# A change to a kernel

A Trainium2 kernel in Tile. Each change is traced through the code before it is run; then its result is given, and at the end why.

## The inputs

From the reference program:

~~~python
D_MODEL = 1024
BATCH = 1
SEQ = 512
DEPTH = 2
DEC_BATCH = 8
DEC_SEQ = 16
PAST_LEN = 128
CHUNK = 64
N_META = 16
D_MIX = D_MODEL
DQK = 64
DVA = 2 * DQK
W_A = D_MIX // 2
H_A = W_A // DVA
C_CONV = D_MIX // 4
CONV_W = 31
DK_C = 64
DV_C = 64
H_C = (D_MIX // 4) // DV_C
D_FF = 2816
FFN_CONV_W = 3
N_BUCKETS = 32
MAX_DIST = 128
Q_BLOCK = 128
REC_BLOCK = 16
EPS = 1e-6
NEG = -1e30
IN_SIZES = (H_A * 2 * DQK, H_A * 2 * DQK, W_A, 2 * C_CONV, H_C * DK_C, H_C * DV_C, H_C * DK_C, H_C * DV_C)
IN_COLS = sum(IN_SIZES)
kernel_name = "hymba_diffattn_conformer_hgrn2_stream"
_drawn_inputs = setup_inputs
def setup_inputs(seed: int = 0) -> dict:
    key = jax.random.key(seed)
    ks = jax.random.split(key, 40)
    def nrm(k, shape, s):
        return jax.random.normal(k, shape, jnp.float32) * s
    return {
        'x_prompt': nrm(ks[0], (BATCH, SEQ, D_MODEL), 1.0),
        'x_sample': nrm(ks[1], (DEC_BATCH, DEC_SEQ, D_MODEL), 1.0),
        'cache_k': nrm(ks[2], (DEPTH, DEC_BATCH, PAST_LEN, H_A, 2, DQK), 1.0),
        'cache_v': nrm(ks[3], (DEPTH, DEC_BATCH, PAST_LEN, H_A, DVA), 1.0),
        'state_conv': nrm(ks[4], (DEPTH, DEC_BATCH, CONV_W - 1, C_CONV), 0.5),
        'state_hgrn': nrm(ks[5], (DEPTH, DEC_BATCH, H_C, DK_C, DV_C), 0.3),
        'state_ffn': nrm(ks[6], (DEPTH, DEC_BATCH, FFN_CONV_W - 1, D_FF), 0.7),
        'meta_tokens': nrm(ks[7], (N_META, D_MODEL), 1.0),
        'rel_bias': nrm(ks[8], (N_BUCKETS, H_A), 0.5),
        'g_mix': 1.0 + nrm(ks[9], (DEPTH, D_MODEL), 0.02),
        'w_in': nrm(ks[10], (DEPTH, D_MODEL, IN_COLS), D_MODEL ** -0.5),
        'g_q': 1.0 + nrm(ks[11], (DEPTH, DQK), 0.02),
        'g_k': 1.0 + nrm(ks[12], (DEPTH, DQK), 0.02),
        'lam_q1': nrm(ks[13], (DEPTH, DQK), 0.1),
        'lam_k1': nrm(ks[14], (DEPTH, DQK), 0.1),
        'lam_q2': nrm(ks[15], (DEPTH, DQK), 0.1),
        'lam_k2': nrm(ks[16], (DEPTH, DQK), 0.1),
        'g_diff': 1.0 + nrm(ks[17], (DEPTH, W_A), 0.02),
        'conv_w': nrm(ks[18], (DEPTH, CONV_W, C_CONV), CONV_W ** -0.5),
        'conv_b': nrm(ks[19], (DEPTH, C_CONV), 0.02),
        'ln_g': 1.0 + nrm(ks[20], (DEPTH, C_CONV), 0.02),
        'ln_b': nrm(ks[21], (DEPTH, C_CONV), 0.02),
        'lb_logits': nrm(ks[22], (DEPTH, H_C * DK_C), 0.5),
        'g_hgrn': 1.0 + nrm(ks[23], (DEPTH, H_C * DV_C), 0.02),
        'w_out': nrm(ks[24], (DEPTH, D_MIX, D_MODEL), D_MIX ** -0.5),
        'g_ffn': 1.0 + nrm(ks[25], (DEPTH, D_MODEL), 0.02),
        'w_up': nrm(ks[26], (DEPTH, D_MODEL, 2 * D_FF), D_MODEL ** -0.5),
        'ffn_conv_w': nrm(ks[27], (DEPTH, FFN_CONV_W, D_FF), FFN_CONV_W ** -0.5),
        'ffn_conv_b': nrm(ks[28], (DEPTH, D_FF), 0.02),
        'w_down': nrm(ks[29], (DEPTH, D_FF, D_MODEL), D_FF ** -0.5),
        'g_final': 1.0 + nrm(ks[30], (D_MODEL,), 0.02),
    }
def setup_inputs(seed=0):
    import zlib
    import numpy as np
    out = dict(_drawn_inputs(seed))
    spreads = {}
    factors = {'g_q': 3.919,
     'g_k': 2.912,
     'g_diff': 4.077,
     'conv_b': 3.295,
     'ln_g': 6.049,
     'ln_b': 6.304,
     'g_hgrn': 7.573,
     'ffn_conv_b': 4.15,
     'g_final': 2.77}
    for name, (base, spread) in spreads.items():
        noise = np.random.default_rng([zlib.crc32(name.encode()), seed]).standard_normal(out[name].shape)
        drawn = base * np.exp(spread * noise) if base else spread * noise
        out[name] = __import__('jax').numpy.asarray(drawn.astype(out[name].dtype))
    for name, factor in factors.items():
        out[name] = (out[name] * factor).astype(out[name].dtype)
    return out
~~~

## The kernel

This version passes the check below. Parts that the changes do not touch are left out, as marked.

~~~python
import math
from contextlib import ExitStack
import numpy as np
import concourse.bass as bass
import concourse.tile as tile
from concourse import mybir
from concourse._compat import with_exitstack
F32 = mybir.dt.float32
F32R = mybir.dt.float32r
I32 = mybir.dt.int32
AF = mybir.ActivationFunctionType
ALU = mybir.AluOpType
AX = mybir.AxisListType
D = 1024
NM = 16
TP = 528
NS = 8
SL = 16
T = 656
HC = 328
PAST = 128
DFF = 2816
NFF = 22
CW = 31
EPS = 1e-6
NEG = -1e30
LS = 656
NSLOT = 57
NDMA = 12
TPS = 2
NU = 3
FE = 2
NR = 4
QES = (0, 0)
NPG = 2
PARTS = (((0, 4), (4, 6), (10, 6), (16, 6)), ((0, 6), (6, 6), (12, 6), (18, 4)))
DOWN = (((11, 4.7), (53, 5), (95, 4.7)), ((25, 5.2), (67, 5.2), (109, 3)))
SPLIT = ((3, 8, 24, 38, 49, 66, 83, 91, 108, 122, 133), (3, 8, 21, 50, 58, 63, 88, 98, 105, 126, 133))
FR = 15
BK = 24
ORDER = "k0 q0 v0 z0 i0 c0 b0 b1 a0 a1 z1 k1 v1 q1 i1 c1 k2 q2 v2 g1 g0 k3 q3 v3"
NW = 4
CA, CB, CC = ((0, 328), (328, 656)), ((12, 334), (334, 656)), ((16, 336), (336, 656))
NE = 7
WA = 2
CF = ((16, 400), (400, 656))
YP = ((1, 4), (1, 4))
LEVELS = (1, 2, 4, 8, 16, 32, 64)
KORD = [4, 5, 6, 7, 0, 1, 2, 3]
COLS, NCOL = {}, 0
# ... lines 51 to 55 left out
NGAIN = 52
def constants():
# ... lines 58 to 62 left out
    for h in LEVELS[1:]:
        s, j = idx[:, None], np.arange(64)[None, :]
        mk.append((s // (2 * h) == j // h) & (s % (2 * h) < h))
    cst["mk"] = np.concatenate(mk, axis=1)
    cst["sm"] = idx[:, None] // 16 == np.arange(8)[None, :]
# ... lines 68 to 81 left out
def pack(x):
    x = {k: np.asarray(v) for k, v in x.items()}
    cst, onehot = constants()
    def ch(a):
        return a.reshape(-1, 128).T
    small = dict(cst)
    for nm, src in (("g_mix", "g_mix"), ("g_ffn", "g_ffn"), ("g_fin", "g_final"), ("g_hgrn", "g_hgrn"), ("ln_g", "ln_g"),
                    ("g_diff", "g_diff"), ("ln_b", "ln_b"), ("conv_b", "conv_b"), ("lb", "lb_logits"),
                    ("ffn_b", "ffn_conv_b"), ("cvw", "conv_w"), ("fcw", "ffn_conv_w")):
        small[nm] = ch(x[src])
    small["g_q"] = np.concatenate([x["g_q"].T, x["g_q"].T])
    small["g_k"] = np.concatenate([x["g_k"].T, x["g_k"].T])
# ... lines 94 to 102 left out
    def blk(w, order=None):
        l, k, n = w.shape
        w = w.reshape(l, k // 128, 128, n // 128, 128)
        if order is not None:
            w = w[:, order]
        return w.transpose(0, 3, 2, 1, 4).reshape(l, n // 128, 128, k)
# ... lines 109 to 113 left out
OUTS = [("y", (8, 128, T - NM)), ("k", (2, 4, 128, T)), ("v", (2, 4, 128, T)), ("conv", (2, 2, 128, 270)),
        ("hgrn_p", (2, 2, 128, 64)), ("hgrn_s", (2, 2, 128, NS * 64)), ("ffn", (2, 128, NFF * 18))]
def unpack(r):
    y = r["y"].reshape(D, T - NM).T
    k = r["k"].transpose(0, 3, 1, 2).reshape(2, T, 4, 2, 64)
    v = r["v"].transpose(0, 3, 1, 2)
    conv = r["conv"].reshape(2, 256, 9, 30).transpose(0, 2, 3, 1)
    hp = r["hgrn_p"].reshape(2, 1, 4, 64, 64)
    hs = r["hgrn_s"].reshape(2, 4, 64, NS, 64).transpose(0, 3, 1, 2, 4)
    ffn = r["ffn"].reshape(2, 128, NFF, 9, 2).transpose(0, 3, 4, 2, 1).reshape(2, 9, 2, DFF)
    out = (y[:TP - NM].reshape(1, 512, D), y[TP - NM:].reshape(NS, SL, D),
           k[:, :TP].reshape(2, 1, TP, 4, 2, 64), v[:, :TP].reshape(2, 1, TP, 4, 128), conv[:, :1], hp, ffn[:, :1],
           k[:, TP:].reshape(2, NS, SL, 4, 2, 64), v[:, TP:].reshape(2, NS, SL, 4, 128), conv[:, 1:], hs, ffn[:, 1:])
    return tuple(np.ascontiguousarray(a) for a in out)
def dims(ap, *d, off=0):
    return bass.AP(ap.tensor, ap.offset + off, [list(ap.ap[0])] + [list(x) for x in d])
@with_exitstack
def trunk_kernel(ctx: ExitStack, tc: tile.TileContext, i: dict, o: dict, depth: int = 2):
    nc = tc.nc
    ctx.enter_context(nc.allow_non_contiguous_dma(reason="head and state slices"))
    const = ctx.enter_context(tc.tile_pool(name="const", bufs=1))
    wraw = ctx.enter_context(tc.tile_pool(name="wraw", bufs=NR))
    wsp = ctx.enter_context(tc.tile_pool(name="wsp", bufs=NW))
    wcb = ctx.enter_context(tc.tile_pool(name="wcb", bufs=NU))
    slots = ctx.enter_context(tc.tile_pool(name="slots", bufs=NSLOT))
    evs = ctx.enter_context(tc.tile_pool(name="evs", bufs=NE))
    small = ctx.enter_context(tc.tile_pool(name="small", bufs=8))
    psd = ctx.enter_context(tc.tile_pool(name="psd", bufs=3, space=bass.MemoryType.PSUM))
    psb = ctx.enter_context(tc.tile_pool(name="psb", bufs=5, space=bass.MemoryType.PSUM))
    V, A, G, PE = nc.vector, nc.scalar, nc.gpsimd, nc.tensor
    def S(name, dt=F32):
        return slots.tile([128, T], dt, tag="S", name=name)
    def SE(name):
        return evs.tile([128, 674], F32, tag="E", name=name)
    def PB(name):
        return psb.tile([128, 512], F32, tag="b", name=name)
    def PD(name):
        return psd.tile([128, 512], F32, tag="d", name=name)
    turn_ = {"n": 0}
    def PX(name):
        turn_["n"] += 1
        return (PD, PB, PB, PD, PB, PB, PD, PB)[turn_["n"] % 8](name)
    QE = [(A.copy, V.tensor_copy, G.tensor_copy)[n] for n in QES]
    HV = [slice(0, HC), slice(HC, T)]
    cst = const.tile([128, NCOL], F32, name="cst")
    xs = [S(f"x{m}") for m in range(8)]
    xdr = tc.dram_tile([8, 128, T], F32, name="x_scr")
    def sm_(name):
        c, w = COLS[name]
        return cst[:, c:c + w]
    ident, b64 = sm_("id"), sm_("b64")
    def mask(n):
        c = COLS["mk"][0] + (n - 1) * 64
        return cst[:, c:c + 64]
    onesd = const.tile([128, 3, 128], F32, name="onesd")
    for n, val in enumerate((1.0 / D, 1.0 / 128, 1.0 / 256)):
        G.memset(onesd[:, n], val)
    epsb = const.tile([128, 1], F32, name="epsb")
    G.memset(epsb, EPS)
    warm = const.tile([128, 1], F32, name="warm")
    A.activation(out=warm, in_=epsb, func=AF.Square)
# ... lines 175 to 177 left out
    V.tensor_scalar(out=gs, in0=gs, scalar1=-0.5, scalar2=None, op0=ALU.mult)
    def par(name, k):
        c = COLS[name][0] + k
        return cst[:, c:c + 1]
    cvw = sm_("cvw")
    fcw = sm_("fcw").rearrange("p (l n) -> p l n", l=2)
    neglam = const.tile([128, 2], F32, name="neglam")
    cvec = const.tile([128, 2], F32, name="cvec")
    lb = const.tile([128, 2, 2], F32, name="lb")
    omlb = const.tile([128, 2, 2], F32, name="omlb")
    gdl = const.tile([128, 8], F32, name="gdl")
    BS8 = const.tile([96, 4, 144], F32, name="BS8")
    scr = tc.dram_tile([4, 128, LS], F32, name="bias_scr")
    def setup():
# ... lines 192 to 199 left out
        lsum = const.tile([128, 2, 2], F32, name="lsum")
        V.tensor_reduce(out=lsum, in_=lprod, op=ALU.add, axis=AX.X)
        lexp = const.tile([128, 2, 2], F32, name="lexp")
        A.activation(out=lexp, in_=lsum, func=AF.Exp)
        V.tensor_tensor(out=neglam, in0=lexp[:, 1], in1=lexp[:, 0], op=ALU.subtract)
# ... lines 205 to 210 left out
        lbe = const.tile([128, 2, 2], F32, name="lbe")
        lbt = const.tile([128, 2], F32, name="lbt")
        lbl = sm_("lb").rearrange("p (l t) -> p l t", l=2)
        V.tensor_tensor(out=lbt, in0=lbl[:, 0], in1=lbl[:, 1], op=ALU.max)
        for l in range(2):
            V.tensor_tensor(out=lbe[:, l], in0=lbl[:, l], in1=lbt, op=ALU.subtract)
        A.activation(out=lbe, in_=lbe, func=AF.Exp)
        V.tensor_tensor(out=lbt, in0=lbe[:, 0], in1=lbe[:, 1], op=ALU.add)
        V.reciprocal(out=lbt, in_=lbt)
        V.memset(lb[:, 0], 0.0)
        V.tensor_tensor(out=lb[:, 1], in0=lbe[:, 1], in1=lbt, op=ALU.mult)
        V.tensor_scalar(out=omlb, in0=lb, scalar1=-1.0, scalar2=1.0, op0=ALU.mult, op1=ALU.add)
# ... lines 223 to 225 left out
        relb = const.tile([32, 4], F32, name="relb")
# ... lines 227 to 230 left out
        V.tensor_scalar(out=rb[:32, :512].rearrange("p (h n) -> p h n", h=4), in0=dims(relb, (1, 4), (0, 128)), scalar1=8.0,
                        scalar2=None, op0=ALU.mult)
        for h in range(4):
            fs = S(f"fs{h}")
            for c in range(2):
                ps = PB(f"bps{h}{c}")
                PE.matmul(ps[:, :HC], lhsT=rb[:32, h * 128:(h + 1) * 128], rhs=oh[:32, HV[c]], start=True, stop=True)
                A.copy(fs[:, HV[c]], ps[:, :HC])
            nc.sync.dma_start(out=scr[h], in_=fs[:, :LS])
        for s3 in range(3):
# ... lines 241 to 244 left out
    qx = [const.tile([128, 9, 2, 16], F32, name=f"qx{n}") for n in range(2)]
    for t in qx:
        G.memset(t, 0.0)
    GPW = 2 + TP + NS * 18
    def norm_r(ones, srcs, nm, cc=CA):
        r = S(f"r_{nm}")
        t = S(f"rt_{nm}")
        for c, (a, b) in enumerate(cc):
            ps = PB(f"np_{nm}{c}")
            n = b - a
            for j, s in enumerate(srcs):
                PE.matmul(ps[:, :n], lhsT=ones, rhs=s[:, a:b], start=j == 0, stop=j == len(srcs) - 1)
            A.activation(out=r[:, a:b], in_=ps[:, :n], func=AF.Abs_reciprocal_sqrt, bias=epsb, scale=1.0)
            A.activation(out=t[:, a:b], in_=r[:, a:b], func=AF.Square)
            V.scalar_tensor_tensor(out=t[:, a:b], in0=ps[:, :n], scalar=EPS, in1=t[:, a:b], op0=ALU.add, op1=ALU.mult)
        a, b = cc[0][0], cc[-1][1]
        V.scalar_tensor_tensor(out=r[:, a:b], in0=t[:, a:b], scalar=-3.0, in1=r[:, a:b], op0=ALU.add, op1=ALU.mult)
        return r
    start = {"on": False}
    def seq(ins):
        if start["on"]:
            tc.keep_in_program_order(ins)
            start[ins.ins.engine] = ins.ins
    def split(src, g, nm, a=0):
        hi = S(f"hi_{nm}", F32R)
        lo = S(f"lo_{nm}", F32R)
        if g is None:
            A.copy(hi[:, a:T], src[:, a:T])
            V.tensor_tensor(out=lo[:, a:T], in0=src[:, a:T], in1=hi[:, a:T].bitcast(F32), op=ALU.subtract)
        else:
            seq(A.activation(out=hi[:, a:T], in_=src[:, a:T], func=AF.Identity, scale=g))
            seq(V.scalar_tensor_tensor(out=lo[:, a:T], in0=src[:, a:T], scalar=g, in1=hi[:, a:T].bitcast(F32), op0=ALU.mult,
                                       op1=ALU.subtract))
        return hi, lo
    def w_load(w, k0, kt, parts=None):
        raw = wraw.tile([128, 8, 128], F32, tag="raw", name="raw")
        for a, b in parts or ((0, kt),):
            nc.sync.dma_start(out=raw[:, a:b], in_=w[:, (k0 + a) * 128:(k0 + b) * 128].rearrange("p (k n) -> p k n", n=128))
        return raw
    def unit_s(name):
        return S(name, F32R)[:, :512].rearrange("p (k n) -> p k n", n=128)
    def w_split(raw, kt, a=0, own=False):
        half = 4 if kt in (4, 8) else 3
        units = []
        while a < kt:
# ... lines 290 to 292 left out
            else:
                hi = wsp.tile([128, 4, 128], F32R, tag="whi", name="whi")
                lo = wsp.tile([128, 4, 128], F32R, tag="wlo", name="wlo")
            seq(A.copy(hi[:, :n], raw[:, a:a + n]))
            seq(V.tensor_tensor(out=lo[:, :n], in0=raw[:, a:a + n], in1=hi[:, :n].bitcast(F32), op=ALU.subtract))
            units += [(hi, lo, m) for m in range(n)]
            a += n
        return units
    def weights(w, k0, kt, own=False):
        return w_split(w_load(w, k0, kt), kt, 0, own)
    def mm3(ps, unit, rr, ab, first, last):
        whi, wlo, n = unit
        hi, lo = rr
        a, b = ab
        for j, (ww, r) in enumerate(((whi, hi), (whi, lo), (wlo, hi))):
            PE.matmul(ps[:, :b - a], lhsT=ww[:, n], rhs=r[:, a:b], start=first and j == 0, stop=last and j == 2)
    def gemm1(units, ks, rhs, nm, ab, P=PD):
        ps = P(f"d_{nm}")
        for k in range(len(ks)):
            mm3(ps, units[k], rhs[ks[k]], ab, k == 0, k == len(ks) - 1)
        return ps
    def gemm(units, ks, rhs, nm, cc=CA, P=PD):
        return [gemm1(units, ks, rhs, f"{c}_{nm}", cc[c], P) for c in range(2)]
    def gemm_group(unit_lists, ks, rhs, nm, cc=CA):
        ps = [[PD(f"e0_{nm}"), PD(f"e1_{nm}")], [PD(f"e2_{nm}"), PB(f"e3_{nm}")], [PB(f"e4_{nm}"), PB(f"e5_{nm}")]]
        last = len(ks) - 1
        for k in range(len(ks)):
            for m, units in enumerate(unit_lists):
                for c in range(2):
                    mm3(ps[m][c], units[k], rhs[ks[k]], cc[c], k == 0, k == last)
        return ps
    def evict_r(ps, r, nm):
        t = SE(nm)
        for c, (a, b) in enumerate(CA):
            V.tensor_tensor(out=t[:, a:b], in0=ps[c][:, :b - a], in1=r[:, a:b], op=ALU.mult)
        return t
    sq_acc = {}
    def sq_add(m, ab=(0, T), E=None):
        a, b = ab
        sq = S(f"sq{m}")
        seq(A.activation(out=sq[:, a:b], in_=xs[m][:, a:b], func=AF.Square))
        if m == 0:
            sq_acc["t"] = sq
        else:
            t = sq_acc["t"]
            seq((E or (V if m == 7 else G)).tensor_tensor(out=t[:, a:b], in0=t[:, a:b], in1=sq[:, a:b], op=ALU.add))
    def add_x(m, ps, cc=CA):
        for c, (a, b) in enumerate(cc):
            V.tensor_tensor(out=xs[m][:, a:b], in0=ps[c][:, :b - a], in1=xs[m][:, a:b], op=ALU.add)
    def x_out(m):
        nc.sync.dma_start(out=xdr[m], in_=xs[m][:, :T])
    def x_in(m, xsrc):
        xs[m] = S(f"x{m}")
        nc.sync.dma_start(out=xs[m][:, :T], in_=xsrc[m])
    def tok_major(src, nm):
        ps = PB(f"tm_{nm}")
        for j in range(4):
            PE.transpose(ps[:, j * 128:(j + 1) * 128], src[:, j * 128:(j + 1) * 128], ident)
        ps2 = PB(f"tm2_{nm}")
        PE.transpose(ps2[:, :128], src[:, 528:656], ident)
        PE.transpose(ps2[:16, 128:256], src[:, 512:528], ident)
        t = S(f"tok_{nm}")
        A.copy(t[:, :512], ps)
        A.copy(t[:, 512:640], ps2[:, :128])
        t2 = small.tile([16, 128], F32, tag="tok2", name="tok2", bufs=2)
        A.copy(t2, ps2[:16, 128:256])
        return t, t2
    def attention(l, h, got, mix):
        def norm_qk(e, nm, gn, sq):
            rr = norm_r(b64, [sq], f"{nm}n{l}{h}")
            V.scalar_tensor_tensor(out=e[:, :T], in0=e[:, :T], scalar=par(gn, l), in1=rr[:, :T], op0=ALU.mult, op1=ALU.mult)
        def square(e, nm):
            sq = S(f"{nm}sq{l}{h}")
            A.activation(out=sq[:, :T], in_=e[:, :T], func=AF.Square)
            return sq
        while ("k", h) not in got:
            yield
        k = got["k", h]
        E8 = S(f"E8{l}{h}")
        nc.sync.dma_start(out=E8[:, :TP], in_=bass.AP(scr.tensor, scr.offset + h * 128 * LS + 127, [[LS - 1, 128], [1, TP]]))
        G.memset(E8[0:64, 464:528], NEG)
        sq = square(k, "k")
        yield
        norm_qk(k, "k", "g_k", sq)
        while ("q", h) not in got:
            yield
        q = got["q", h]
        sq = square(q, "q")
        yield
        norm_qk(q, "q", "g_q", sq)
        nc.sync.dma_start(out=o["k"][l, h], in_=k[:, :T])
        while ("v", h) not in got:
            yield
        vt, vt2 = tok_major(got["v", h], f"v{l}{h}")
        nc.sync.dma_start(out=o["v"][l, h], in_=got["v", h][:, :T])
        oh_ = S(f"oh{l}{h}")
        P, AT = {}, {}
        def scores(t):
            nk = 144 + 128 * t
            q0 = 16 + 128 * t
            mx = small.tile([128, 4], F32, tag="mx", name="mx")
            sm = small.tile([128, 2], F32, tag="sm", name="sm")
            p = [S(f"p{c}_{l}{h}{t}") for c in range(2)]
            nn = 1 if t < 3 else 2
            w = nk // nn
            ps = PB(f"sc{l}{h}{t}") if t == 0 else None
            for c in range(2):
                for n in range(nn):
                    if t > 0:
                        ps, o0 = PB(f"sc{l}{h}{t}{c}{n}"), 0
                    else:
                        o0 = c * 256
                    PE.matmul(ps[:, o0:o0 + w], lhsT=q[64 * c:64 * c + 64, q0:q0 + 128],
                              rhs=k[64 * c:64 * c + 64, n * w:(n + 1) * w], start=True, stop=True)
                    V.tensor_tensor_reduce(out=p[c][:, n * w:(n + 1) * w], in0=ps[:, o0:o0 + w],
                                           in1=E8[:, TP - nk + n * w:TP - nk + (n + 1) * w], op0=ALU.add, op1=ALU.max,
                                           accum_out=mx[:, n * 2 + c:n * 2 + c + 1], scale=0.125, scalar=-3.0e38)
            if nn == 2:
                V.tensor_tensor(out=mx[:, 0:2], in0=mx[:, 0:2], in1=mx[:, 2:4], op=ALU.max)
            V.tensor_scalar(out=mx[:, 0:2], in0=mx[:, 0:2], scalar1=-1.0, scalar2=None, op0=ALU.mult)
            for c in range(2):
                A.activation(out=p[c][:, :nk], in_=p[c][:, :nk], func=AF.Exp, bias=mx[:, c:c + 1], scale=1.0,
                             accum_out=sm[:, c:c + 1])
            V.reciprocal(out=sm, in_=sm)
            V.tensor_tensor(out=sm[:, 1:2], in0=sm[:, 1:2], in1=neglam[:, l:l + 1], op=ALU.mult)
            G.tensor_scalar(out=p[0][:, :nk], in0=p[0][:, :nk], scalar1=sm[:, 0:1], scalar2=0.0, op0=ALU.mult, op1=ALU.add)
            V.scalar_tensor_tensor(out=p[0][:, :nk], in0=p[1][:, :nk], scalar=sm[:, 1:2], in1=p[0][:, :nk], op0=ALU.mult,
                                   op1=ALU.add)
            P[t] = p[0]
        def turn(t):
            nk = 144 + 128 * t
            p = P.pop(t)
            aT = S(f"aT{l}{h}{t}")
            ps = PB(f"aTp{l}{h}{t}")
            for j in range(t + 1):
                PE.transpose(ps[:, j * 128:(j + 1) * 128], p[:, j * 128:(j + 1) * 128], ident)
            ps2 = PB(f"aTq{l}{h}{t}")
            PE.transpose(ps2[:16, :128], p[:, nk - 16:nk], ident)
            A.copy(aT[:, :(t + 1) * 128], ps[:, :(t + 1) * 128])
            A.copy(aT[:16, 512:640], ps2[:16, :128])
            AT[t] = aT
        def pv(t):
            q0 = 16 + 128 * t
            aT = AT.pop(t)
            po = PB(f"po{l}{h}{t}")
            for j in range(t + 1):
                PE.matmul(po[:, :128], lhsT=vt[:, j * 128:(j + 1) * 128], rhs=aT[:, j * 128:(j + 1) * 128], start=j == 0,
                          stop=False)
            if t < 3:
                PE.matmul(po[:, :128], lhsT=vt[:16, (t + 1) * 128:(t + 2) * 128], rhs=aT[:16, 512:640], start=False, stop=True)
            else:
                PE.matmul(po[:, :128], lhsT=vt2, rhs=aT[:16, 512:640], start=False, stop=True)
            A.copy(oh_[:, q0:q0 + 128], po[:, :128])
        x = qx[h % 2]
        kp, vp = [], []
        def past(nm, lst):
            for g in range(2):
                t = S(f"{nm}{l}{h}{g}")
                nc.sync.dma_start(out=t[:, :512], in_=i[nm][l, h, :, g * 512:(g + 1) * 512])
                lst.append(t)
        sv = {}
        def s_scores():
            ps = PB(f"ss{l}{h}")
            for s in range(9):
                g, s3 = s // 3, s % 3
                kk = min(s, 7)
                own = k[:, 528 + 16 * s:544 + 16 * s] if s < 8 else k[:, 0:16]
                out = ps[32 * s3:32 * s3 + 32, g * 144:g * 144 + 144]
                lq = x[:, s].rearrange("p c t -> p (c t)")
                PE.matmul(out[:, :128], lhsT=lq, rhs=kp[kk // 4][:, (kk % 4) * 128:(kk % 4) * 128 + 128], start=True, stop=True)
                PE.matmul(out[:, 128:], lhsT=lq, rhs=own, start=True, stop=True)
            pw = S(f"pw{l}{h}")
            pwv = pw[:96, :432].rearrange("p (g n) -> p g n", g=3)
            psv = ps[:96, :432].rearrange("p (g n) -> p g n", g=3)
            V.tensor_tensor(out=pwv, in0=psv, in1=dims(BS8[:, h], (0, 3), (1, 144)), op=ALU.add)
            V.memset(pwv[64:96, 2, :128], NEG)
            mx = small.tile([128, 3], F32, tag="mx3", name="mx3")
            sm = small.tile([128, 3], F32, tag="sm3", name="sm3")
            V.tensor_reduce(out=mx[:96], in_=pwv, op=ALU.max, axis=AX.X)
            V.tensor_scalar(out=mx[:96], in0=mx[:96], scalar1=-0.125, scalar2=None, op0=ALU.mult)
            for g in range(3):
                A.activation(out=pwv[:, g], in_=pwv[:, g], func=AF.Exp, bias=mx[:96, g:g + 1], scale=0.125,
                             accum_out=sm[:96, g:g + 1])
            V.reciprocal(out=sm[:96], in_=sm[:96])
            V.tensor_scalar(out=sm[:96], in0=sm[:96], scalar1=cvec[:96, l:l + 1], scalar2=None, op0=ALU.mult)
            selw = S(f"selw{l}{h}")[:96, :288].rearrange("p (g n) -> p g n", g=3)
            for g in range(3):
                V.tensor_scalar(out=selw[:, g], in0=sm_("sel")[:96], scalar1=sm[:96, g:g + 1], scalar2=None, op0=ALU.mult)
            po = S(f"pown{l}{h}")
            pov = po[:96, :384].rearrange("p (g s k) -> p g s k", g=3, s=8)
            for g in range(3):
                V.tensor_tensor(out=pov[:, g], in0=dims(pw[:96, g * 144 + 128:], (0, 8), (1, 16)),
                                in1=dims(sm_("own")[:96, 8 * g:], (1, 8), (0, 16)), op=ALU.mult)
            sv.update(pwv=pwv, po=po, selw=selw)
        def s_turn():
            pwv, po, selw = sv["pwv"], sv["po"], sv["selw"]
            ps = PB(f"sa{l}{h}")
            for g in range(3):
                n = 3 if g < 2 else 2
                PE.matmul(ps[:, g * 96:g * 96 + 32 * n], lhsT=pwv[:, g, :128], rhs=selw[:, g, :32 * n], start=True, stop=True)
                PE.matmul(ps[:, 256 + g * 48:256 + g * 48 + 16 * n], lhsT=po[:96, g * 128:(g + 1) * 128],
                          rhs=selw[:, g].rearrange("p (s t) -> p s t", t=32)[:, :n, :16], start=True, stop=True)
            PE.matmul(ps[:16, 384:400], lhsT=pwv[:, 2, 128:144], rhs=selw[:, 2, 64:80], start=True, stop=True)
            a = S(f"sA{l}{h}")
            A.copy(a[:, :384], ps[:, :384])
            A.copy(a[:16, 384:400], ps[:16, 384:400])
            sv["a"] = a
        def s_pv():
            a = sv["a"]
            ps = PB(f"so{l}{h}")
            for s in range(8):
                PE.matmul(ps[32 * (s % 4):32 * (s % 4) + 32, (s // 4) * 128:(s // 4) * 128 + 128], lhsT=a[:, s * 32:(s + 1) * 32],
                          rhs=vp[s // 4][:, (s % 4) * 128:(s % 4) * 128 + 128], start=True, stop=True)
            t = S(f"sot{l}{h}")
            A.copy(t[:, :256], ps[:, :256])
            sv["t"] = t
        def s_out():
            a, t = sv["a"], sv["t"]
            ps = PB(f"sp{l}{h}")
            PE.matmul(ps[:, :128], lhsT=vt[:, 512:640], rhs=a[:, 256:384], start=True, stop=True)
            PE.matmul(ps[:, 128:144], lhsT=vt[:16, 0:128], rhs=a[:16, 384:400], start=True, stop=True)
            for g in range(2):
                PE.transpose(ps[:, 256 + g * 128:384 + g * 128], t[:, g * 128:(g + 1) * 128], ident)
            A.copy(oh_[:, 528:656], ps[:, :128])
            A.copy(oh_[:, 0:16], ps[:, 128:144])
            os_ = oh_[:, 528:656].rearrange("p (s t) -> p s t", s=8)
            V.tensor_tensor(out=os_, in0=ps[:, 256:512].rearrange("p (s t) -> p s t", s=8)[:, :, :16], in1=os_, op=ALU.add)
        scores(3)
        for c in range(2):
            pr = slice(64 * c, 64 * c + 64)
            G.tensor_copy(x[pr, :8, c], q[pr, 528:656].rearrange("p (s t) -> p s t", s=8))
            G.tensor_copy(x[pr, 8, c], q[pr, 0:16])
        yield
        scores(2)
        yield
        turn(3)
        scores(1)
        past("cache_k", kp)
        yield
        pv(3)
        turn(2)
        s_scores()
        yield
        scores(0)
        turn(1)
        pv(2)
        s_turn()
        past("cache_v", vp)
        yield
        turn(0)
        pv(1)
        s_pv()
        yield
        pv(0)
        s_out()
        sq = square(oh_, "o")
        yield
        rr = norm_r(onesd[:, 1], [sq], f"on{l}{h}")
        V.tensor_tensor(out=oh_[:, :T], in0=oh_[:, :T], in1=rr[:, :T], op=ALU.mult)
        mix[h] = oh_, gdl[:, 4 * l + h:4 * l + h + 1]
    def conv(l, t, got, accs):
        while ("gb", t) not in got or ("ga", t) not in got:
            yield
        ga, gb = got["ga", t], got["gb", t]
        A.activation(out=gb[:, :T], in_=gb[:, :T], func=AF.Sigmoid)
        u = S(f"u{l}{t}")
        ust = S(f"us{l}{t}")[:, :NS * 46].rearrange("p (s n) -> p s n", s=8)
        nc.sync.dma_start(out=ust[:, :, 0:30], in_=i["state_conv"][l, t].rearrange("p (s n) -> p s n", s=8))
        G.memset(u[:, 0:30], 0.0)
        V.tensor_tensor(out=u[:, 30:30 + TP], in0=ga[:, :TP], in1=gb[:, :TP], op=ALU.mult)
        V.tensor_tensor(out=ust[:, :, 30:46], in0=ga[:, TP:T].rearrange("p (s n) -> p s n", s=8),
                        in1=gb[:, TP:T].rearrange("p (s n) -> p s n", s=8), op=ALU.mult)
        cc = S(f"cvc{l}{t}")
        A.copy(cc[:, :30], u[:, TP:TP + 30])
        G.tensor_copy(cc[:, 30:270].rearrange("p (s n) -> p s n", s=8), ust[:, :, 16:46])
        nc.sync.dma_start(out=o["conv"][l, t], in_=cc[:, :270])
        yield
        acc, acc2 = S(f"cva{l}{t}"), S(f"cvb{l}{t}")
        def tap(j):
            wj = cvw[:, l * 62 + j * 2 + t:l * 62 + j * 2 + t + 1]
            return wj, u[:, j:j + TP], ust[:, :, j:j + 16]
        def halves(a):
            return a[:, :TP], a[:, TP:T].rearrange("p (s n) -> p s n", s=8)
        NV = CW - NDMA
        dma_at = {n * NV // NDMA: n for n in range(NDMA)}
        sums = [acc2, S(f"cvd{l}{t}")]
        for j in range(NV):
            wj, up, us_ = tap(j)
            ap_, as_ = halves(acc)
            if j == 0:
                cb = par("conv_b", 2 * l + t)
                V.tensor_scalar(out=ap_, in0=up, scalar1=wj, scalar2=cb, op0=ALU.mult, op1=ALU.add)
                V.tensor_scalar(out=as_, in0=us_, scalar1=wj, scalar2=cb, op0=ALU.mult, op1=ALU.add)
            else:
                V.scalar_tensor_tensor(out=ap_, in0=up, scalar=wj, in1=ap_, op0=ALU.mult, op1=ALU.add)
                V.scalar_tensor_tensor(out=as_, in0=us_, scalar=wj, in1=as_, op0=ALU.mult, op1=ALU.add)
            if j in dma_at:
                n = dma_at[j]
                wj, up, us_ = tap(NV + n)
                dst = sums[n] if n < 2 else S(f"cvt{l}{j}{t}")
                dp, ds = halves(dst)
                A.activation(out=dp, in_=up, func=AF.Copy, scale=wj)
                A.activation(out=ds, in_=us_, func=AF.Copy, scale=wj)
                if n >= 2:
                    G.dma_start(out=sums[n % 2][:, :T], in_=dst[:, :T], accum_op=ALU.add)
# ... lines 598 to 602 left out
    def conv_norm(l, accs, mix):
# ... lines 604 to 613 left out
        for t in range(2):
            sq = S(f"cvq{l}{t}")
            A.activation(out=sq[:, :T], in_=acc[t][:, :T], func=AF.Square)
            sqs.append(sq)
        yield
        rr = norm_r(onesd[:, 2], sqs, f"ln{l}")
        for t in range(2):
            V.tensor_tensor(out=acc[t][:, :T], in0=acc[t][:, :T], in1=rr[:, :T], op=ALU.mult)
            A.activation(out=acc[t][:, :T], in_=acc[t][:, :T], func=AF.Silu, bias=par("ln_b", 2 * l + t),
                         scale=par("ln_g", 2 * l + t))
            mix[4 + t] = acc[t], None
    def hgrn(l, p, got, mix):
        while ("z", p) not in got:
            yield
        z = got["z", p]
        f = S(f"f{l}{p}")
        kk = z
        A.activation(out=f[:, :T], in_=z[:, :T], func=AF.Sigmoid)
        A.activation(out=kk[:, :T], in_=z[:, :T], func=AF.Sigmoid, scale=-1.0)
        if l > 0:
            V.tensor_scalar(out=f[:, :T], in0=f[:, :T], scalar1=omlb[:, l, p:p + 1], scalar2=lb[:, l, p:p + 1],
                            op0=ALU.mult, op1=ALU.add)
            V.tensor_scalar(out=kk[:, :T], in0=kk[:, :T], scalar1=omlb[:, l, p:p + 1], scalar2=None, op0=ALU.mult)
        while ("i", p) not in got:
            yield
        iv = got["i", p]
        vt = S(f"hvt{l}{p}")
        ps = PB(f"hvp{l}{p}")
        for c in range(4):
            PE.transpose(ps[:, c * 128:(c + 1) * 128], iv[:, 16 + 128 * c:144 + 128 * c], ident)
        ps2 = PB(f"hvq{l}{p}")
        PE.transpose(ps2[:, :128], iv[:, 528:656], ident)
        PE.transpose(ps2[:16, 128:256], iv[:, 0:16], ident)
        A.copy(vt[:, :512], ps)
        A.copy(vt[:, 512:640], ps2[:, :128])
        vm = small.tile([16, 128], F32, tag="vm", name="vm", bufs=2)
        A.copy(vm, ps2[:16, 128:256])
        while ("qc", p) not in got:
            yield
        q = got["qc", p]
        att, qos = [], []
        atm = small.tile([16, 2, 16], F32, tag="atm", name="atm", bufs=2)
        def later(x, h):
            return x.rearrange("p (b two t) -> p b two t", two=2, t=h)[:, :, 1]
        def spread(n):
            h = LEVELS[n]
            lo_, n_ = (0, T) if h <= 8 else (16, 512)
            for hh, eng in enumerate(QE):
                pr = slice(64 * hh, 64 * hh + 64)
                eng(qos[n % 2][pr, hh * HC:hh * HC + n_ // 2].rearrange("p (b t) -> p b t", t=h), later(q[pr, lo_:lo_ + n_], h))
        def level(n):
            h = LEVELS[n]
            mk, qo = mask(n).bitcast(I32), qos[n % 2]
            m0 = 8 if h <= 8 else 0
            both = lambda j, n: dims(qo[:, j:], (HC, 2), (1, n))
            ps = PB(f"hl{l}{p}{n}")
# ... lines 670 to 672 left out
            if h <= 8:
                ps2 = PB(f"hm{l}{p}{n}")
                PE.matmul(ps2[:, :128], lhsT=kk[:, 528:656], rhs=both(264, 64), start=True, stop=True)
                PE.matmul(ps2[:16, 128:144], lhsT=kk[:, 0:16], rhs=both(0, 8), start=True, stop=True)
            for hh in range(2):
                V.copy_predicated(out=later(att[hh][:, :512], h), mask=dims(mk, (0, 4), (1, 64)),
                                  data=dims(ps[:, 64 * hh:], (128, 4), (1, 64)))
                if h <= 8:
                    V.copy_predicated(out=later(att[hh][:, 512:640], h), mask=mk, data=ps2[:, 64 * hh:64 * hh + 64])
                    V.copy_predicated(out=later(atm[:, hh], h), mask=mk[:16, :8], data=ps2[:16, 128 + 8 * hh:136 + 8 * hh])
        prod = S(f"hpr{l}{p}")
        V.tensor_tensor(out=prod[:, :T], in0=q[:, :T], in1=kk[:, :T], op=ALU.mult)
        V.tensor_tensor(out=q[:, :T], in0=q[:, :T], in1=f[:, :T], op=ALU.mult)
        even, odd = (lambda a: dims(a, (2, HC))), (lambda a: dims(a, (2, HC), off=1))
        prod2 = S(f"hps{l}{p}")
        V.tensor_tensor(out=prod2[:, :HC], in0=even(kk), in1=odd(q), op=ALU.mult)
# ... lines 689 to 694 left out
        ps = PB(f"hd{l}{p}2")
        PE.matmul(ps[:, :HC], lhsT=b64, rhs=prod2[:, :HC], start=True, stop=True)
        V.scalar_tensor_tensor(out=prod2[:, :HC], in0=ps[:, :HC], scalar=64.0, in1=even(iv), op0=ALU.mult, op1=ALU.mult)
        V.tensor_tensor(out=odd(od), in0=odd(od), in1=prod2[:, :HC], op=ALU.add)
        totals = {1: f[:, :T]}
        for n, h in enumerate(LEVELS):
            if n == 0:
                for hh in range(2):
                    qos.append(S(f"qo{l}{p}{hh}"))
                    G.memset(qos[hh], 0.0)
            elif n == 1:
                for hh in range(2):
                    att.append(S(f"att{l}{p}{hh}"))
                    G.memset(att[hh][:, :640], 0.0)
                G.memset(atm, 0.0)
            if n > 0:
                level(n)
            lo_, n_ = (0, T) if h <= 8 else (16, 512)
            nb = n_ // (2 * h)
            tv = totals[h].rearrange("p (b two) -> p b two", two=2)
            qv = q[:, lo_:lo_ + n_].rearrange("p (b two t) -> p b two t", b=nb, two=2)
            kv = kk[:, lo_:lo_ + n_].rearrange("p (b two t) -> p b two t", b=nb, two=2)
            nt = S(f"tot{l}{p}{h}") if h <= 2 else small.tile([128, nb], F32, tag=f"tot{nb}", name="tot", bufs=2)
# ... lines 718 to 726 left out
            if h == 8:
                t16 = nt
                totals[16] = nt[:, 1:33]
            else:
                totals[2 * h] = nt[:, :nb]
            if h == 32:
# ... lines 733 to 737 left out
        ps = PB(f"hkp{l}{p}")
        for c in range(4):
            PE.transpose(ps[:, c * 128:(c + 1) * 128], kk[:, 16 + 128 * c:144 + 128 * c], ident)
        ps2 = PB(f"hkq{l}{p}")
        PE.transpose(ps2[:, :128], kk[:, 528:656], ident)
        PE.transpose(ps2[:16, 128:256], kk[:, 0:16], ident)
        A.copy(kt[:, :512], ps)
        A.copy(kt[:, 512:640], ps2[:, :128])
        km = small.tile([16, 128], F32, tag="km", name="km", bufs=2)
        A.copy(km, ps2[:16, 128:256])
        otok = small.tile([128, 128], F32, tag="otok", name="otok", bufs=2)
        smask = sm_("sm")
        vxs = []
        for hh in range(2):
# ... lines 752 to 760 left out
            G.tensor_tensor(out=vx[:, :512].rearrange("p (s v) -> p s v", s=8),
                            in0=dims(vt[:, 512 + 64 * hh:], (0, 8), (1, 64)), in1=dims(smask, (1, 8), (0, 64)), op=ALU.mult)
            vxs.append(vx)
        sall = S(f"hsall{l}{p}")[:, :640].rearrange("p (c n) -> p c n", c=5)
        G.memset(sall, 0.0)
# ... lines 766 to 768 left out
        ps = PB(f"hsc{l}{p}")
        for c in range(4):
            cs = slice(c * 128, (c + 1) * 128)
            PE.matmul(ps[:, cs], lhsT=kt[:, cs], rhs=vt[:, cs], start=True, stop=True)
        for hh in range(2):
            pr = slice(64 * hh, 64 * hh + 64)
# ... lines 775 to 790 left out
        V.tensor_tensor(out=s1[:, :512], in0=s1[:, :512], in1=pst, op=ALU.add)
        nc.sync.dma_start(out=o["hgrn_s"][l, p], in_=s1[:, :512])
        yield
        po = PB(f"ho{l}{p}")
        for c in range(4):
            cs = slice(c * 128, (c + 1) * 128)
            for hh in range(2):
                pr = slice(64 * hh, 64 * hh + 64)
                PE.matmul(po[pr, cs], lhsT=vt[:, c * 128 + 64 * hh:c * 128 + 64 * hh + 64], rhs=att[hh][:, cs],
                          start=True, stop=False, skip_group_check=True)
            PE.matmul(po[:, cs], lhsT=sall[:, c], rhs=q[:, 16 + 128 * c:144 + 128 * c], start=False, stop=True,
                      skip_group_check=True)
        pq = PB(f"hq{l}{p}")
        for hh in range(2):
            pr = slice(64 * hh, 64 * hh + 64)
            PE.matmul(pq[pr, :128], lhsT=vt[:, 512 + 64 * hh:576 + 64 * hh], rhs=att[hh][:, 512:640], start=True,
                      stop=False, skip_group_check=True)
        PE.matmul(pq[:, :128], lhsT=otok, rhs=ident, start=False, stop=True, skip_group_check=True)
        for hh in range(2):
            pr = slice(64 * hh, 64 * hh + 64)
            PE.matmul(pq[pr, 128:144], lhsT=vm[:, pr], rhs=atm[:, hh], start=True, stop=True, skip_group_check=True)
        oc = S(f"hoc{l}{p}")
        V.tensor_tensor(out=oc[:, 16:528], in0=po, in1=od[:, 16:528], op=ALU.add)
        V.tensor_tensor(out=oc[:, 528:656], in0=pq[:, :128], in1=od[:, 528:656], op=ALU.add)
        V.tensor_tensor(out=oc[:, 0:16], in0=pq[:, 128:144], in1=od[:, 0:16], op=ALU.add)
        sq = S(f"hsq{l}{p}")
        A.activation(out=sq[:, :T], in_=oc[:, :T], func=AF.Square)
        while ("gc", p) not in got:
            yield
        gc = got["gc", p]
        A.activation(out=gc[:, :T], in_=gc[:, :T], func=AF.Silu)
        yield
        rr = norm_r(b64, [sq], f"hn{l}{p}")
        V.tensor_tensor(out=oc[:, :T], in0=oc[:, :T], in1=rr[:, :T], op=ALU.mult)
        V.scalar_tensor_tensor(out=oc[:, :T], in0=oc[:, :T], scalar=par("g_hgrn", 2 * l + p), in1=gc[:, :T], op0=ALU.mult,
                               op1=ALU.mult)
        mix[6 + p] = oc, None
    def ffn_state(l):
        gpast = S(f"gpast{l}")[:, :NFF * 16]
        nc.sync.dma_start(out=gpast, in_=i["state_ffn"][l])
        return gpast.rearrange("p (f n) -> p f n", f=NFF)
    def combos(ra, rb):
        raw = dict(a1=ra[:, :4], a2=ra[:, 4:], b1=rb[:, :4], b2=rb[:, 4:])
        def comb(x, y, op):
            t = wcb.tile([128, 4, 128], F32, tag="wcb", name="wcb")
            G.tensor_tensor(out=t, in0=x, in1=y, op=op)
            return t
        def unit(x):
            hi = wsp.tile([128, 4, 128], F32R, tag="whi", name="whi")
            lo = wsp.tile([128, 4, 128], F32R, tag="wlo", name="wlo")
            A.copy(hi, x)
            V.tensor_tensor(out=lo, in0=x, in1=hi.bitcast(F32), op=ALU.subtract)
            return [(hi, lo, m) for m in range(4)]
# ... lines 844 to 852 left out
    def strassen(wa, wb, tm, nm, w, dst, done):
        st, uu = {}, {}
        def u(n):
            if not st:
                st[0] = S(f"us_{nm}")
            return st[0][:, :w] if n % 2 == 0 else st[0][:, HC:HC + w]
        def put(i, c, ps, u):
            for out, a, b, v in dst(i, c):
                V.tensor_tensor(out=out, in0=v(ps[:, a:b]), in1=v(u[:, a:b]), op=ALU.add)
        def add(n, ps, x):
            uu[n] = u(n)
            V.tensor_tensor(out=uu[n], in0=ps[:, :w], in1=x, op=ALU.add)
        def take(n, ps):
            if n == 0:
                uu[0] = u(0)
                A.copy(uu[0], ps[:, :w])
            elif n == 1:
                put(0, 0, ps, uu[0])
# ... lines 871 to 876 left out
            elif n == 5:
                add(3, ps, uu[1])
                put(1, 1, ps, uu[2])
                done(1)
            else:
                put(0, 1, ps, uu[3])
                done(0)
        units, un, res = [], {}, {}
        def step(n):
            def prep():
                if n == 0:
                    units.append(combos(w_load(wa, 0, 8), w_load(wb, 0, 8)))
                un[n] = next(units[0])
            def mul():
                ps = res[n] = PX(f"d_{nm}{n}")
                for k in range(4):
                    mm3(ps, un[n][k], tm[k][n], (0, w), k == 0, k == 3)
            return 1, prep, mul, lambda: take(n, res.pop(n))
        return [step(n) for n in range(7)]
    def factors(l, r, cc):
        (a0, a1), (b0, b1) = cc
        w = a1 - a0
        src = []
        for k in range(4):
            for m in (k, k + 4):
# ... lines 902 to 910 left out
            G.tensor_tensor(out=t2, in0=b22, in1=t1, op=ALU.subtract)
            src.append((b11, b21, t2, t3, t4, t1, b22))
        out = [[] for k in range(4)]
        for n in range(7):
            for k in range(4):
                b11, b21, t2, t3, t4, t1, b22 = src[k]
                if n == 1:
                    G.tensor_tensor(out=t3, in0=b22, in1=xs[k][:, b0:b1], op=ALU.subtract)
                    G.tensor_tensor(out=t4, in0=b21, in1=t2, op=ALU.subtract)
                x = src[k][n]
                t = S(f"fh{l}{k}{n}", F32R)
                hi, lo = t[:, :w], t[:, HC:HC + w]
                A.copy(hi, x)
                V.tensor_tensor(out=lo, in0=x, in1=hi.bitcast(F32), op=ALU.subtract)
                out[k].append((hi, lo))
            yield out
    def by_stream(x):
        return x.rearrange("p (s n) -> p s n", s=8)
    def gate_in(l, ft, gpast, a0):
        g = SE(f"gp{l}{ft}")
        if a0 == 0:
            G.memset(g[:, 0:2], 0.0)
        gs = by_stream(g[:, 2 + TP:])
        G.tensor_copy(gs[:, :, 0:2], by_stream(gpast[:, ft]))
        return g, gs
# ... lines 936 to 941 left out
        A.activation(out=a[:, a0:n], in_=g[:, 2 + a0:2 + n], func=AF.Identity, bias=par("ffn_b", l * NFF + ft), scale=fw(2))
        def tap(j):
            V.scalar_tensor_tensor(out=a[:, a0:n], in0=g[:, j + a0:j + n], scalar=fw(j), in1=a[:, a0:n], op0=ALU.mult,
                                   op1=ALU.add)
            if j == 0:
                A.activation(out=a[:, a0:n], in_=a[:, a0:n], func=AF.Gelu_apprx_tanh)
# ... lines 948 to 953 left out
    same = lambda x: x
    def gate_dst(g, gs, cc):
        (c0, c1), (d0, d1) = cc
        n0 = TP - d0
        return [[(g[:, 2 + c0:2 + c1], 0, c1 - c0, same)],
                [(g[:, 2 + d0:2 + TP], 0, n0, same), (gs[:, :, 2:18], n0, n0 + 128, by_stream)]]
    ks8 = list(range(8))
    for l in range(depth):
# ... lines 962 to 1003 left out
        def advance(gens):
            for g in list(gens):
                try:
                    next(g)
                except StopIteration:
                    gens.remove(g)
# ... lines 1010 to 1062 left out
        def plain_gate(ft, ps):
            g, gs_ = gate_in(l, ft, gpast, a0)
            for c, dd in enumerate(gate_dst(g, gs_, cx)):
                for out, a, b, v in dd:
                    V.tensor_tensor(out=out, in0=v(ps[c][:, a:b]), in1=v(r[:, cx[c][0] + a:cx[c][0] + b]), op=ALU.mult)
            gates[ft] = gate_out(l, ft, g, gs_, gout, a0)
# ... lines 1069 to 1087 left out
        def up_gate(p):
            fts = (2 * p, 2 * p + 1)
            gg = {}
            def dst(n, c):
                if n not in gg:
                    gg[n] = gate_in(l, fts[n], gpast, a0)
                return gate_dst(*gg[n], cx)[c]
            def done(n):
                gates[fts[n]] = gate_out(l, fts[n], *gg[n], gout, a0, later)
            return strassen(wu[fts[0]], wu[fts[1]], tm, f"g{l}{p}", cw, dst, done)
# ... lines 1098 to 1100 left out
            def dst(n, c):
                if n not in vv:
                    vv[n] = S(f"gv{l}{fts[n]}")
                return [(vv[n][:, cx[c][0]:cx[c][1]], 0, cw, same)]
            def done(n):
                ft, v = fts[n], vv[n]
                a, av = gates.pop(ft)
                G.tensor_tensor(out=v[:, a0:TP], in0=v[:, a0:TP], in1=a[:, a0:TP], op=ALU.mult)
                vs_ = by_stream(v[:, TP:T])
                G.tensor_tensor(out=vs_, in0=vs_, in1=av, op=ALU.mult)
                vals[ft] = v
            return strassen(wu[NFF + fts[0]], wu[NFF + fts[1]], tm, f"v{l}{p}", cw, dst, done)
        def val_split(ft):
            gts[ft] = split(vals.pop(ft), None, f"g{l}{ft}", a0)
        def down(n, last=False):
            f0, nf = PARTS[l][n]
            ks = list(range(f0, f0 + nf))
            un, res = {}, {}
            def step(m):
                def prep():
                    un[m] = weights(wd[m], f0, nf)
                    if last:
                        x_in(m, xdr)
                def mul():
                    res[m] = gemm(un.pop(m), ks, gts, f"dn{l}{n}{m}", cy, PX)
                def take():
                    if not last:
                        d = S(f"dd{l}{n}{m}")
                        for ps, (a, b) in zip(res.pop(m), cy):
                            A.copy(d[:, a:b], ps[:, :b - a])
                        G.dma_start(out=xdr[m][:, a0:T], in_=d[:, a0:T], accum_op=ALU.add)
                    else:
                        add_x(m, res.pop(m), cy)
                        sq_add(m, E=V)
                        hs.append(split(xs[m], par("g_mix", 8 * (l + 1) + m), f"h{l + 1}{m}"))
                        x_out(m)
# ... lines 1137 to 1140 left out
        parts = [down(n) for n in range(3)]
        def split_at(n):
            for p, at in enumerate(SPLIT[l]):
                if at == n:
                    steps.append((0, None, None, lambda p=p: later.extend(
                        [lambda ft=ft: val_split(ft) for ft in (2 * p, 2 * p + 1)])))
# ... lines 1147 to 1210 left out
def kernel(**inputs):
# ... lines 1212 to 1215 left out
    for name, a in pack(inputs).items():
        arrays[f"in_{name}"] = a
        ins[name] = nc.dram_tensor(f"in_{name}", a.shape, mybir.dt.from_np(a.dtype), kind="ExternalInput").ap()
    for name, shape in OUTS:
        outs[name] = nc.dram_tensor(f"out_{name}", shape, F32, kind="ExternalOutput").ap()
# ... lines 1221 to 1225 left out
~~~

## The check

Each version is built for the chip and then run in the instruction-level simulator with its race detector on. The run must end, and the outputs must be finite and agree with the reference within bounds. A version can fail by a data race, a semaphore race, a deadlock, NaN or inf, wrong values, a read of memory that it has not written, or a refusal by the build. The simulator fills memory that was never written with NaN and refuses most reads of bytes that still belong to an earlier tile. Tile gives a tile its slot at its first write; tiles of one tag take their slots in the order in which the code first writes them, while other ready work may be reordered; a deadlock over slots is found when the kernel is built.

## Change 1, to the kernel above

~~~diff
--- before.py
+++ after.py
@@ -347,10 +347,10 @@
     def tok_major(src, nm):
         ps = PB(f"tm_{nm}")
         for j in range(4):
-            PE.transpose(ps[:, j * 128:(j + 1) * 128], src[:, j * 128:(j + 1) * 128], ident)
+            PE.transpose(ps[:, j * 128:(j + 1) * 128], src[:, 16 + j * 128:144 + j * 128], ident)
         ps2 = PB(f"tm2_{nm}")
         PE.transpose(ps2[:, :128], src[:, 528:656], ident)
-        PE.transpose(ps2[:16, 128:256], src[:, 512:528], ident)
+        PE.transpose(ps2[:16, 128:256], src[:, 0:16], ident)
         t = S(f"tok_{nm}")
         A.copy(t[:, :512], ps)
         A.copy(t[:, 512:640], ps2[:, :128])
@@ -395,18 +395,17 @@
             p = [S(f"p{c}_{l}{h}{t}") for c in range(2)]
             nn = 1 if t < 3 else 2
             w = nk // nn
-            ps = PB(f"sc{l}{h}{t}") if t == 0 else None
-            for c in range(2):
-                for n in range(nn):
-                    if t > 0:
-                        ps, o0 = PB(f"sc{l}{h}{t}{c}{n}"), 0
-                    else:
-                        o0 = c * 256
-                    PE.matmul(ps[:, o0:o0 + w], lhsT=q[64 * c:64 * c + 64, q0:q0 + 128],
+            parts = []
+            for n in range(nn):
+                for c in range(2):
+                    ps = PB(f"sc{l}{h}{t}{c}{n}")[:, :w]
+                    PE.matmul(ps, lhsT=q[64 * c:64 * c + 64, q0:q0 + 128],
                               rhs=k[64 * c:64 * c + 64, n * w:(n + 1) * w], start=True, stop=True)
-                    V.tensor_tensor_reduce(out=p[c][:, n * w:(n + 1) * w], in0=ps[:, o0:o0 + w],
-                                           in1=E8[:, TP - nk + n * w:TP - nk + (n + 1) * w], op0=ALU.add, op1=ALU.max,
-                                           accum_out=mx[:, n * 2 + c:n * 2 + c + 1], scale=0.125, scalar=-3.0e38)
+                    parts.append((n, c, ps))
+            for n, c, ps in parts:
+                V.tensor_tensor_reduce(out=p[c][:, n * w:(n + 1) * w], in0=ps,
+                                       in1=E8[:, TP - nk + n * w:TP - nk + (n + 1) * w], op0=ALU.add, op1=ALU.max,
+                                       accum_out=mx[:, n * 2 + c:n * 2 + c + 1], scale=0.125, scalar=-3.0e38)
             if nn == 2:
                 V.tensor_tensor(out=mx[:, 0:2], in0=mx[:, 0:2], in1=mx[:, 2:4], op=ALU.max)
             V.tensor_scalar(out=mx[:, 0:2], in0=mx[:, 0:2], scalar1=-1.0, scalar2=None, op0=ALU.mult)
@@ -419,30 +418,27 @@
             V.scalar_tensor_tensor(out=p[0][:, :nk], in0=p[1][:, :nk], scalar=sm[:, 1:2], in1=p[0][:, :nk], op0=ALU.mult,
                                    op1=ALU.add)
             P[t] = p[0]
+        aTm = S(f"aTm{l}{h}")
         def turn(t):
-            nk = 144 + 128 * t
             p = P.pop(t)
             aT = S(f"aT{l}{h}{t}")
             ps = PB(f"aTp{l}{h}{t}")
             for j in range(t + 1):
-                PE.transpose(ps[:, j * 128:(j + 1) * 128], p[:, j * 128:(j + 1) * 128], ident)
+                PE.transpose(ps[:, j * 128:(j + 1) * 128], p[:, 16 + j * 128:144 + j * 128], ident)
             ps2 = PB(f"aTq{l}{h}{t}")
-            PE.transpose(ps2[:16, :128], p[:, nk - 16:nk], ident)
+            PE.transpose(ps2[:16, :128], p[:, 0:16], ident)
             A.copy(aT[:, :(t + 1) * 128], ps[:, :(t + 1) * 128])
-            A.copy(aT[:16, 512:640], ps2[:16, :128])
+            A.copy(aTm[:16, t * 128:(t + 1) * 128], ps2[:16, :128])
             AT[t] = aT
-        def pv(t):
-            q0 = 16 + 128 * t
-            aT = AT.pop(t)
-            po = PB(f"po{l}{h}{t}")
-            for j in range(t + 1):
-                PE.matmul(po[:, :128], lhsT=vt[:, j * 128:(j + 1) * 128], rhs=aT[:, j * 128:(j + 1) * 128], start=j == 0,
-                          stop=False)
-            if t < 3:
-                PE.matmul(po[:, :128], lhsT=vt[:16, (t + 1) * 128:(t + 2) * 128], rhs=aT[:16, 512:640], start=False, stop=True)
-            else:
-                PE.matmul(po[:, :128], lhsT=vt2, rhs=aT[:16, 512:640], start=False, stop=True)
-            A.copy(oh_[:, q0:q0 + 128], po[:, :128])
+        def pv():
+            po = PB(f"po{l}{h}")
+            PE.matmul(po, lhsT=vt2, rhs=aTm[:16, :512], start=True, stop=False, skip_group_check=True)
+            for t in (3, 2, 1, 0):
+                aT = AT.pop(t)
+                for j in range(t + 1):
+                    PE.matmul(po[:, t * 128:(t + 1) * 128], lhsT=vt[:, j * 128:(j + 1) * 128],
+                              rhs=aT[:, j * 128:(j + 1) * 128], start=False, stop=j == t, skip_group_check=True)
+            A.copy(oh_[:, 16:528], po)
         x = qx[h % 2]
         kp, vp = [], []
         def past(nm, lst):
@@ -510,7 +506,7 @@
             a, t = sv["a"], sv["t"]
             ps = PB(f"sp{l}{h}")
             PE.matmul(ps[:, :128], lhsT=vt[:, 512:640], rhs=a[:, 256:384], start=True, stop=True)
-            PE.matmul(ps[:, 128:144], lhsT=vt[:16, 0:128], rhs=a[:16, 384:400], start=True, stop=True)
+            PE.matmul(ps[:, 128:144], lhsT=vt2, rhs=a[:16, 384:400], start=True, stop=True)
             for g in range(2):
                 PE.transpose(ps[:, 256 + g * 128:384 + g * 128], t[:, g * 128:(g + 1) * 128], ident)
             A.copy(oh_[:, 528:656], ps[:, :128])
@@ -529,21 +525,18 @@
         scores(1)
         past("cache_k", kp)
         yield
-        pv(3)
         turn(2)
         s_scores()
         yield
         scores(0)
         turn(1)
-        pv(2)
         s_turn()
         past("cache_v", vp)
         yield
         turn(0)
-        pv(1)
         s_pv()
         yield
-        pv(0)
+        pv()
         s_out()
         sq = square(oh_, "o")
         yield
~~~

### Trace

1. The hunks, in the diff's order.
- `tok_major`: the four block transposes now read `src` columns 16..527, and the 16-row transpose reads columns 0..15. Tags: PSUM `b`, slot tag `S`, and `tok2` (bufs=2).
- `scores`: the loop becomes n outer and c inner. Each (n, c) gets its own `PB` tile, and all matmuls are written before all reduces. Touches tag `b` (5 banks), `p[c]` and `mx`.
- `turn`: the block transposes shift by 16 columns, and the 16-key part goes to a new tile `aTm` (tag `S`).
- `pv`: one call for the head and one bank `po` for 512 queries, with `skip_group_check`.
- `s_out`: the meta product uses `vt2` instead of `vt[:16, 0:128]`.
- Schedule: `pv(3)`, `pv(2)`, `pv(1)` and `pv(0)` are replaced by one `pv()` before `s_out()`.

2. `tok_major` indices. For j = 0 the source is 16:144, for j = 2 it is 272:400, and for j = 3 it is 400:528, so 128 wide each. `vt[:, j*128:(j+1)*128]` therefore holds tokens 16+128j onward, with tokens on partitions. `PE.transpose(ps2[:16, 128:256], src[:, 0:16], ident)` gives a 16 by 128 result, copied whole to `vt2`, so `vt2` is tokens 0..15. Columns 512:640 still hold tokens 528..655. Every token 0..655 is held once, and every copied PSUM byte was written by a transpose.

3. Do `p` and `vt` agree block by block? At t = 3, nk = 528 and q0 = 400. Transposes read `p` at 16:144 up to 400:528, ending exactly at nk. At t = 0, nk = 144, so the only block is 16:144. At t = 1, nk = 272 and the last block is 144:272. `p[:, 0:16]` holds the meta keys. `aT` block j therefore has keys 16+128j.., matching `vt` block j, and `aTm` holds keys 0..15, matching `vt2`. All keys 0..nk-1 are covered once. The mask in `E8` is applied by column in `scores`, at the unchanged slice `TP - nk + n * w`, so it is unaffected.

4. `scores`, arithmetic. At t = 3, nn = 2 and w = 264; `ps` is `PB(...)[:, :264]`, which is 1056 bytes of a 2048-byte bank. The reduces land in `mx` columns n*2+c: (0,0)→0, (0,1)→1, (1,0)→2, (1,1)→3, and the later max folds 2:4 into 0:2 as before. At t = 2, w = 400, and at t = 0, w = 144. At t = 0 each c now has its own bank, where the two row groups (q partitions 0 and 64) formerly shared one. With back-to-back matmuls on row groups 0 and 64, the Trainium skill's PSUM page warns about two row tiles writing one bank; here each writes its own tile.

5. Can four `b` tiles written ahead of the reduces starve a pool of five? The reduce of (0,0) needs only its own matmul, `E8`, `mx` and a slot for `p[0]`; it does not need (1,1). If the fourth matmul lacks a bank, the first reduce is still ready work and frees one. No reduce waits for a later bank, so there is no cycle in this loop. `p[0]` is still first written before `p[1]`, as (0,0) precedes (0,1).

6. `pv`, written bits. The first matmul is `PE.matmul(po, lhsT=vt2, rhs=aTm[:16, :512], start=True, stop=False, ...)`: K = 16, M = 128, N = 512, exactly one fp32 bank. Per the PSUM page of the Trainium skill, a starting matmul clears the bits of the whole bank on its quadrants, overwrites, and sets the bits of its columns. M = 128 covers all quadrants and N = 512 all columns, so every bit is set. All later ones have `start=False` and accumulate: t = 3 adds four products to 384:512, t = 2 three to 256:384, t = 1 two, t = 0 one. No second start occurs in the bank, so no partial sum is cleared. The `stop=j == t` flags vary by column range, but the same page measures the last flag as without effect, and `skip_group_check=True` is passed on each.

7. Is the K = 16 then K = 128 mix in one bank a row-tile conflict? Both start at partition 0. The TensorE page states that matmuls start and end in program order, and the second operand spans all rows including the first's group, so the two are not disjoint row tiles running side by side. The old `pv` mixed the same heights in one bank in the opposite order, so the operand forms are legal.

8. Are `aTm` bytes all written before `pv()`? `A.copy(aTm[:16, t * 128:(t + 1) * 128], ps2[:16, :128])` runs for t = 3, 2, 1, 0, filling columns 384:512, 256:384, 128:256, 0:128 on partitions 0..15. `turn(0)` sits one yield before `pv()`. The read `aTm[:16, :512]` touches exactly that area. Column block t is also query block t in `po`. `aT` columns 512:640 are no longer read anywhere printed. `AT.pop(t)` finds all four entries.

9. `oh_` coverage. `A.copy(oh_[:, 16:528], po)` writes 512 columns; `s_out` then writes 528:656 and 0:16 before `square(oh_, "o")` reads 0:656. Query block t belongs at 16+128t, which is offset t*128 in `po`. `s_out` pairs `vt2` (tokens 0..15) with `a[:16, 384:400]`, whose rows are keys 0..15 from `pwv[:, 2, 128:144]`. The old `vt[:16, 0:128]` would now be tokens 16..31, and that reader was changed.

10. Lifetime of `tok2`, bufs = 2: `vt2` is now read through `s_out`, six yields after `tok_major`, where formerly its last read was `pv(3)`. Would three heads hold one at once? In `ORDER`, v0 is item 2, q1 item 13, v2 item 18 and v3 item 23. If a generator advances about once per item, head 0 ends near item 9, head 1 runs about 14 to 20, head 2 about 18 to 25, head 3 from 23 on. At most two overlap. The advancing loop is in lines left out, so its pace is an estimate. Even with a third, the blocked copy would hold one `b` bank while the first head's `pv` remained reorderable.

11. Lifetime of `S` slots, 57: `aT3`, `aT2` and `aT1` now stay until `pv()`. Against that, `oh_` is first written at `pv()` instead of at `pv(3)`, and `aTm` takes its place. At the step with `scores(0)`, the old live set was `aT2`, `aT1`, `oh_`, while the new one is `aT3`, `aT2`, `aT1`, `aTm`: one more. At `turn(0)`, old `aT1`, `aT0`, `oh_` against new four `aT` plus `aTm`: two more, but by then `q`, `k`, `E8`, the `kp` pair, the `p` tiles and `pw` have had their last reads. So a head's own peak rises by about one slot. Total occupancy with the other generators cannot be formed from the printed lines, so a deadlock here stays possible but unshown.

12. Weighing. Values, masks, written bits and coverage all agree. The riskiest new access is the shared accumulation in `po`, closed by the full-width `start=True` matmul over `aTm[:16, :512]`. The ranked residual risk is slot deadlock from the three held `aT` tiles, then the longer `tok2` hold; neither is established. The forecast is that the version passes.

Verdict before the run: it passes the check (chance of passing: 82 in 100).

### Result

The version passed the check. It also gave the right result on a Trainium2 chip.

## Why change 1 passed

A near version failed with a data race:

~~~text
PsumBankConflict: PSUM bank conflict (core 0): PE WRITE(sc000_1123) and the earlier PE WRITE(sc000_1123) both use PSUM bank 7, partitions 0-31, and nothing orders them: the earlier instruction is PE instruction #509 and engine PE is only synchronized with PE instructions through #435. PSUM collision: two Tensor Engine matmuls from different row tiles (stationary operands at SBUF partitions 0 and 64, tiling mode 64x128) write the same PSUM bank quadrant (partitions 0-127 and 0-127) without ordering. The PE array runs different row tiles of one tiling mode concurrently; on trn2 this is NRT error 1004 (PSUM_COLLISION) at 4 or more fp32 columns per matmul and silently wrong sums at 1-2 columns.
[cut]
~~~

From that version to this one:

~~~diff
--- before.py
+++ after.py
@@ -396,9 +396,8 @@
             nn = 1 if t < 3 else 2
             w = nk // nn
-            one = PB(f"sc{l}{h}{t}") if t == 0 else None
             parts = []
             for n in range(nn):
                 for c in range(2):
-                    ps = one[:, c * 256:c * 256 + w] if t == 0 else PB(f"sc{l}{h}{t}{c}{n}")[:, :w]
+                    ps = PB(f"sc{l}{h}{t}{c}{n}")[:, :w]
                     PE.matmul(ps, lhsT=q[64 * c:64 * c + 64, q0:q0 + 128],
                               rhs=k[64 * c:64 * c + 64, n * w:(n + 1) * w], start=True, stop=True)
@@ -432,15 +431,13 @@
             A.copy(aTm[:16, t * 128:(t + 1) * 128], ps2[:16, :128])
             AT[t] = aT
-        po_ = {}
-        def pv(t):
-            if not po_:
-                po_[0] = PB(f"po{l}{h}")
-            aT = AT.pop(t)
-            for j in range(t + 1):
-                PE.matmul(po_[0][:, t * 128:(t + 1) * 128], lhsT=vt[:, j * 128:(j + 1) * 128],
-                          rhs=aT[:, j * 128:(j + 1) * 128], start=j == 0, stop=False, skip_group_check=True)
-        def pv_meta():
-            PE.matmul(po_[0], lhsT=vt2, rhs=aTm[:16, :512], start=False, stop=True, skip_group_check=True)
-            A.copy(oh_[:, 16:528], po_[0])
+        def pv():
+            po = PB(f"po{l}{h}")
+            PE.matmul(po, lhsT=vt2, rhs=aTm[:16, :512], start=True, stop=False, skip_group_check=True)
+            for t in (3, 2, 1, 0):
+                aT = AT.pop(t)
+                for j in range(t + 1):
+                    PE.matmul(po[:, t * 128:(t + 1) * 128], lhsT=vt[:, j * 128:(j + 1) * 128],
+                              rhs=aT[:, j * 128:(j + 1) * 128], start=False, stop=j == t, skip_group_check=True)
+            A.copy(oh_[:, 16:528], po)
         x = qx[h % 2]
         kp, vp = [], []
@@ -538,11 +535,7 @@
         yield
         turn(0)
-        pv(3)
-        pv(2)
         s_pv()
         yield
-        pv(1)
-        pv(0)
-        pv_meta()
+        pv()
         s_out()
         sq = square(oh_, "o")
~~~

The likeliest break is the t = 0 score pair. The change writes all matmuls before all reduces, and the two c matmuls take stationary operands `q[64 * c:64 * c + 64, ...]` at partitions 0 and 64, which are different row tiles. `ps = PB(f"sc{l}{h}{t}{c}{n}")[:, :w]` keeps it right: each matmul has its own live tile, and so its own bank.

The near version's `one[:, c * 256:c * 256 + w] if t == 0` put both 144-column outputs in one bank. The message names that pair: two PE writes of `sc000_1123` (l, h and t all 0), bank 7, stationary operands at partitions 0 and 64, the earlier being #509 while PE was synchronized only through #435. Disjoint columns do not help.

The deciding rule is in the message and in the Trainium skill's PSUM page: different row tiles of one tiling mode may not write one bank quadrant unordered. Tile gives two TensorE writes queue order only.

The kernel before the change also shared a bank at t = 0. There the c = 0 `V.tensor_tensor_reduce` stood between the matmuls, and the c = 1 matmul waited for that read of the bank.

In `po`, the full-width `start=True` meta matmul sets every written-bit before the rest accumulate.

The trace in hindsight. The forecast was right. Step 4 decided it: it named row groups 0 and 64, the formerly shared bank at t = 0, and "here each writes its own tile". Step 6 closes the other real risk, a second start in `po`.

The recounts hold: w = 144, 400 and 264, 1056 bytes, six yields up to `s_out`, and five against three tiles at `turn(0)`.

Step 10 rested on the unprinted pace of `advance`, and its remark on a third head was a guess. Step 11 could not total the slots. The pass settles both doubts for this build: neither `tok2` nor the 57 slots deadlock.

To carry over. When matmuls are hoisted ahead of the reads that separated them, check whether any two with stationary operands at different start partitions still share a PSUM bank, since the removed read may have been their only ordering.
